# Start-up path: the zero tile for the TensorE warm-up matmuls and the early Sqrt table load, with its SBUF overlay

A Trainium2 kernel in raw Bass, reviewed for correctness before it was run.

## The reference

~~~python
import jax, jax.numpy as jnp
from jax import lax
import numpy as np
D_MODEL = 1024
BATCH = 1
SEQ = 512
DEPTH = 2
SB_HEAD_DIM = 64
SB_HEADS = D_MODEL // 128
SB_WIDTH = SB_HEADS * SB_HEAD_DIM
BLOCK_Q = 128
RET_HEADS = D_MODEL // 256
RET_QK_DIM = 128
RET_V_DIM = 2 * RET_QK_DIM
RET_QK_WIDTH = RET_HEADS * RET_QK_DIM
RET_V_WIDTH = RET_HEADS * RET_V_DIM
RET_CHUNK = 128
ROPE_BASE = 10000.0
SPLIT_SIZES = (SB_WIDTH, SB_WIDTH, SB_WIDTH,
               RET_QK_WIDTH, RET_QK_WIDTH, RET_V_WIDTH,
               RET_V_WIDTH,
               2 * D_MODEL)
IN_COLS = sum(SPLIT_SIZES)
SPLIT_POINTS = tuple(int(v) for v in np.cumsum(SPLIT_SIZES)[:-1])
D_FF = ((8 * D_MODEL // 3 + 127) // 128) * 128
CONV_WIDTH = 3
EPS = 1e-6
kernel_name = "hybrid_stickbreaking_retention_convffn"
def rms_norm(x, g):
    xf = x.astype(jnp.float32)
    y = xf * lax.rsqrt(jnp.mean(xf * xf, axis=-1, keepdims=True) + EPS)
    return (y * g.astype(jnp.float32)).astype(x.dtype)
def rotary(t, pos):
    half = t.shape[-1] // 2
    inv = ROPE_BASE ** (-jnp.arange(half, dtype=jnp.float32) / half)
    ang = pos[:, None] * inv[None, :]
    cos = jnp.cos(ang)[None, :, None, :]
    sin = jnp.sin(ang)[None, :, None, :]
    t = t.astype(jnp.float32)
    t1, t2 = t[..., :half], t[..., half:]
    return jnp.concatenate([t1 * cos - t2 * sin, t1 * sin + t2 * cos], axis=-1)
def stick_breaking_attention(q, k, v):
    S = q.shape[2]
    scale = q.shape[-1] ** -0.5
    outs = []
    for i in range(S // BLOCK_Q):
        end = (i + 1) * BLOCK_Q
        qs = q[:, :, i * BLOCK_Q:end]
        kk, vv = k[:, :, :end], v[:, :, :end]
        z = jnp.einsum('bhqd,bhkd->bhqk', qs, kk).astype(jnp.float32) * scale
        t_idx = i * BLOCK_Q + jnp.arange(BLOCK_Q)[:, None]
        s_idx = jnp.arange(end)[None, :]
        mask = s_idx < t_idx
        log_keep = jnp.where(mask, jax.nn.log_sigmoid(-z), 0.0)
        suffix = lax.cumsum(log_keep, axis=3, reverse=True) - log_keep
        a = jnp.where(mask, jnp.exp(jax.nn.log_sigmoid(z) + suffix), 0.0)
        outs.append(jnp.einsum('bhqk,bhkd->bhqd', a, vv.astype(jnp.float32)))
    return jnp.concatenate(outs, axis=2)
def retention_chunkwise(q, k, v, log_gamma):
    B, H, S, dk = q.shape
    dv = v.shape[-1]
    C = RET_CHUNK
    nC = S // C
    qc = q.reshape(B, H, nC, C, dk)
    kc = k.reshape(B, H, nC, C, dk)
    vc = v.reshape(B, H, nC, C, dv)
    pos = jnp.arange(C, dtype=jnp.float32)
    lg = log_gamma[:, None, None]
    diff = pos[:, None] - pos[None, :]
    decay = jnp.where(diff >= 0, jnp.exp(jnp.maximum(diff, 0.0) * lg), 0.0)
    scores = jnp.einsum('bhcnd,bhcmd->bhcnm', qc, kc) * decay[None, :, None]
    inner = jnp.einsum('bhcnm,bhcme->bhcne', scores, vc)
    zeta = jnp.exp((C - 1 - pos)[None, :] * log_gamma[:, None])
    xi = jnp.exp((pos + 1)[None, :] * log_gamma[:, None])
    chunk_decay = jnp.exp(C * log_gamma)[None, :, None, None]
    kv = jnp.einsum('bhcmd,bhcme->cbhde', kc * zeta[None, :, None, :, None], vc)
    def step(state, kv_c):
        return state * chunk_decay + kv_c, state
    _, prev_states = lax.scan(step, jnp.zeros((B, H, dk, dv), jnp.float32), kv)
    cross = jnp.einsum('bhcnd,cbhde->bhcne', qc, prev_states) * xi[None, :, None, :, None]
    return (inner + cross).reshape(B, H, S, dv)
def head_group_norm(o, g):
    mu = jnp.mean(o, axis=-1, keepdims=True)
    var = jnp.mean(jnp.square(o - mu), axis=-1, keepdims=True)
    y = (o - mu) * lax.rsqrt(var + EPS)
    B, S = o.shape[:2]
    return y.reshape(B, S, -1) * g.astype(jnp.float32)
def hybrid_mixer(x, norm_g, w_in, b_gate, sb_w_out, ret_norm_g, ret_w_out, w_o):
    B, S, _ = x.shape
    h = rms_norm(x, norm_g)
    proj = h @ w_in
    q_sb, k_sb, v_sb, q_r, k_r, v_r, g_r, gates = jnp.split(proj, SPLIT_POINTS, axis=-1)
    def heads(t, n):
        return t.reshape(B, S, n, -1).transpose(0, 2, 1, 3)
    o_sb = stick_breaking_attention(heads(q_sb, SB_HEADS), heads(k_sb, SB_HEADS), heads(v_sb, SB_HEADS))
    o_sb = o_sb.transpose(0, 2, 1, 3).reshape(B, S, SB_WIDTH).astype(x.dtype)
    y_a = o_sb @ sb_w_out
    pos = jnp.arange(S, dtype=jnp.float32)
    qr = rotary(q_r.reshape(B, S, RET_HEADS, RET_QK_DIM), pos).transpose(0, 2, 1, 3)
    kr = (rotary(k_r.reshape(B, S, RET_HEADS, RET_QK_DIM), pos) * RET_QK_DIM ** -0.5).transpose(0, 2, 1, 3)
    vr = heads(v_r, RET_HEADS).astype(jnp.float32)
    log_gamma = jnp.log1p(-jnp.exp2(-5.0 - jnp.arange(RET_HEADS, dtype=jnp.float32)))
    o_r = retention_chunkwise(qr, kr, vr, log_gamma).transpose(0, 2, 1, 3)
    o_r = head_group_norm(o_r, ret_norm_g) * jax.nn.silu(g_r.astype(jnp.float32))
    y_b = o_r.astype(x.dtype) @ ret_w_out
    gate = jax.nn.sigmoid((gates + b_gate).astype(jnp.float32))
    g_a, g_b = gate[..., :D_MODEL], gate[..., D_MODEL:]
    merged = (g_a * y_a.astype(jnp.float32) + g_b * y_b.astype(jnp.float32)).astype(x.dtype)
    return merged @ w_o
def conv_ffn(x, norm_g, w_up, conv_w, conv_b, w_down):
    h = rms_norm(x, norm_g)
    a, b = jnp.split(h @ w_up, 2, axis=-1)
    a = lax.conv_general_dilated(a, conv_w[:, None, :], window_strides=(1,),
                                 padding=[(CONV_WIDTH - 1, 0)],
                                 dimension_numbers=('NWC', 'WIO', 'NWC'),
                                 feature_group_count=D_FF) + conv_b
    return (jax.nn.silu(a) * b) @ w_down
def setup_inputs(seed: int = 0) -> dict:
    key = jax.random.key(seed)
    ks = jax.random.split(key, 16)
    f32 = jnp.float32
    def dense(k, shape, fan_in):
        return jax.random.normal(k, shape, f32) * fan_in ** -0.5
    def gain(k, shape):
        return 1.0 + 0.02 * jax.random.normal(k, shape, f32)
    return {
        "x": jax.random.normal(ks[0], (BATCH, SEQ, D_MODEL), f32),
        "attn_norm": gain(ks[1], (DEPTH, D_MODEL)),
        "w_in": dense(ks[2], (DEPTH, D_MODEL, IN_COLS), D_MODEL),
        "b_gate": 0.02 * jax.random.normal(ks[3], (DEPTH, 2 * D_MODEL), f32),
        "sb_w_out": dense(ks[4], (DEPTH, SB_WIDTH, D_MODEL), SB_WIDTH),
        "ret_norm": gain(ks[5], (DEPTH, RET_V_WIDTH)),
        "ret_w_out": dense(ks[6], (DEPTH, RET_V_WIDTH, D_MODEL), RET_V_WIDTH),
        "w_o": dense(ks[7], (DEPTH, D_MODEL, D_MODEL), D_MODEL),
        "ffn_norm": gain(ks[8], (DEPTH, D_MODEL)),
        "w_up": dense(ks[9], (DEPTH, D_MODEL, 2 * D_FF), D_MODEL),
        "conv_w": dense(ks[10], (DEPTH, CONV_WIDTH, D_FF), CONV_WIDTH),
        "conv_b": 0.02 * jax.random.normal(ks[11], (DEPTH, D_FF), f32),
        "w_down": dense(ks[12], (DEPTH, D_FF, D_MODEL), D_FF),
        "final_norm": gain(ks[13], (D_MODEL,)),
    }
def reference(x, attn_norm, w_in, b_gate, sb_w_out, ret_norm, ret_w_out, w_o,
              ffn_norm, w_up, conv_w, conv_b, w_down, final_norm):
    for l in range(DEPTH):
        x = x + hybrid_mixer(x, attn_norm[l], w_in[l], b_gate[l], sb_w_out[l],
                             ret_norm[l], ret_w_out[l], w_o[l]).astype(x.dtype)
        x = x + conv_ffn(x, ffn_norm[l], w_up[l], conv_w[l], conv_b[l], w_down[l]).astype(x.dtype)
    return rms_norm(x, final_norm)
_drawn_inputs = setup_inputs
def setup_inputs(seed=0):
    import zlib
    import numpy as np
    out = dict(_drawn_inputs(seed))
    spreads = {}
    factors = {'b_gate': 8.0, 'ret_norm': 5.769, 'ffn_norm': 2.809, 'conv_b': 3.518, 'final_norm': 2.749}
    for name, (base, spread) in spreads.items():
        noise = np.random.default_rng([zlib.crc32(name.encode()), seed]).standard_normal(out[name].shape)
        drawn = base * np.exp(spread * noise) if base else spread * noise
        out[name] = __import__('jax').numpy.asarray(drawn.astype(out[name].dtype))
    for name, factor in factors.items():
        out[name] = (out[name] * factor).astype(out[name].dtype)
    return out
~~~

## The kernel before

This version read memory that it had not written, or went out of bounds:

~~~text
RuntimeError: Attempt to read data for sbuf tensor warm_97 (id: 54) accessed memory that's potentially conflicting with
  - warm_f_96 (line 86, 
~~~

Parts that the change does not touch are left out, as marked.

~~~python
from contextlib import ExitStack
import concourse.bass as bass
from concourse import mybir
ALU = mybir.AluOpType
ACT = mybir.ActivationFunctionType
F32 = mybir.dt.float32
F32R = mybir.dt.float32r
BF16 = mybir.dt.bfloat16
P = 128
S = 512
D = 1024
DEPTH = 2
KT = D // P
TT = S // P
SB_HEADS = 8
SB_PAIRS = SB_HEADS // 2
RET_HEADS = 4
FT = 22
EPS = 1e-6
RING = 4
SLAB = 1024
AHEAD = 3
V_SLABS = 12
IN_UNITS = 20
# ... lines 25 to 29 left out
SLABS = DOWN0 + FT
SLOT_USES = [(SLABS - s + RING - 1) // RING for s in range(RING)]
WO_TILE = 2 * (IN_UNITS + 8)
UP_TILE = WO_TILE + 8
DOWN_TILE = UP_TILE + 2 * FT
TILES = DOWN_TILE + 8
TILE_CREDIT = 8
SLOT_CREDIT = RING
PAR_ATTN, PAR_FFN, PAR_RET, PAR_BG, PAR_CONV = 0, 8, 16, 24, 40
NPAR = PAR_CONV + 4 * FT
BLK = {0: 0, 1: 512, 3: 896, 2: 1024}
WIDTH = {c: S - P * c for c in range(TT)}
ECOLS = 1280
DECS = 2 * S + RET_HEADS
CHUNK_DECAY = [(1.0 - 2.0 ** (-5 - r)) ** P for r in range(RET_HEADS)]
QK_AT = {17 + 3 * h if h else 16: h for h in range(SB_HEADS)}
TURN_AT = {19 + 3 * h: h for h in range(SB_HEADS)}
PV_AT = {20 + 3 * h: h for h in range(SB_HEADS)}
RA_AT = {42 + 3 * r: r for r in range(RET_HEADS)}
RB_AT = {43 + 3 * r: r for r in range(RET_HEADS)}
RC_AT = {44 + 3 * r: r for r in range(RET_HEADS)}
RT_AT = {45 + 3 * r if r < RET_HEADS - 1 else 55: r for r in range(RET_HEADS)}
NORM1_AT = 3
GR_TILE, GATE_TILE = 16, 24
SILU_AT = 42
SIGMOID_AT = {46: range(0, 10), 51: range(10, 16)}
DVE_OUT = 6
EARLY = 2
HALF = SLAB // 2
WARM_UP = 8
def unit_at(i):
    if V_SLABS <= i < YA0 and (i - V_SLABS) % 2 == 1:
        j = (i - V_SLABS) // 2
        for kind, first, n in (("qk", 0, 4), ("rot", 4, 4), ("gr", 8, 4), ("gate", 12, 8)):
            if first <= j < first + n:
                return kind, j - first, j
    if YA0 <= i < YB0:
        return "ya", i - YA0, IN_UNITS + i - YA0
    if YB0 <= i < WO0 and (i - YB0) % 2 == 1:
        return "yb", (i - YB0) // 2, IN_UNITS + 4 + (i - YB0) // 2
    if WO0 <= i < UP0 and (i - WO0) % 2 == 1:
        return "wo", (i - WO0) // 2, IN_UNITS + 8 + (i - WO0) // 2
    return None
def trunk(nc, xt, wts, par, consts, rope, decay, out):
    with ExitStack() as ctx:
        def sem(name):
            return ctx.enter_context(nc.semaphore(name))
        at = [(nc.sbuf_base + 31) // 32 * 32]
        def sb(name, shape, dt, where=None):
            n = 1
            for s in shape[1:]:
                n *= s
            size = n * {BF16: 2, mybir.dt.uint8: 1}.get(dt, 4)
            if where is None:
                where = at[0]
                at[0] += (size + 31) // 32 * 32
            return nc.alloc_sbuf_tensor_at(name, shape, dt, offset=where)
        K = 1024
        x = sb("x", [P, KT, S], F32)
        u_hi = sb("u_hi", [P, KT, S], F32R)
        u_lo = sb("u_lo", [P, KT, S], F32R)
        w_hi = sb("w_hi", [P, RING, SLAB], F32R)
        ring_at = at[0]
        w_raw = sb("w_raw", [P, RING, SLAB], F32)
        w_lo = sb("w_lo", [P, RING, SLAB], F32R, ring_at)
        rinv = sb("rinv", [P, S], F32)
        pars = sb("pars", [P, DEPTH * NPAR + KT], F32)
        cst = sb("cst", [P, 3, P], F32)
        idf, onesf, halff = cst[:, 0, :], cst[:, 1, :], cst[:, 2, 0:TT]
        epsw = cst[:, 2, TT:2 * TT]
        epsf = cst[:, 2, TT:TT + 1]
        mark = sb("mark", [P, ECOLS], mybir.dt.uint8)
        live = sb("live", [P, P], BF16)
        rcol = sb("rcol", [P, TT], F32)
        stats = sb("stats", [P, TT, 6], F32)
        scratch = sb("scratch", [P, TT], F32)
        mv = sb("mv", [P, TT, 2], F32)
        rstd = sb("rstd", [P, 2, TT], F32)
        M = at[0]
        QK, VS, RQK, VR_, SG_, G_ = M, M + 16 * K, M + 32 * K, M + 48 * K, M + 64 * K, M + 80 * K
        TMP = M + 112 * K
        q2 = sb("q2", [P, SB_HEADS, S], F32R, QK)
        k2 = sb("k2", [P, SB_HEADS, S], F32R, G_)
        q_lo = sb("q_lo", [P, SB_PAIRS, S], F32R, G_ + 22 * K)
        qk_tmp = sb("qk_tmp", [P, 2, S], F32, SG_ + 8 * K)
        osb = sb("osb", [P, SB_PAIRS, 2, S], F32R, QK)
        otmp = sb("otmp", [P, S], F32, G_ + 30 * K)
        v2 = sb("v2", [P, TT, SB_HEADS, 2, 64], F32R, VS)
        dec = sb("dec", [P, DECS], F32, VS)
        fade = dec[:, 0:S].rearrange("p (r t) -> p r t", r=RET_HEADS)
        xi = dec[:, S:2 * S].rearrange("p (r t) -> p r t", r=RET_HEADS)
        zeta = dec[:, 2 * S:DECS]
        k_t = sb("k_t", [P, TT - 1, P], F32, VS + 5 * K)
        q_x = sb("q_x", [P, TT - 1, P], F32, VS + 7 * K)
        state = sb("state", [P, TT - 1, 256], F32, VS + 9 * K)
        qk_r = sb("qk_r", [P, RET_HEADS, 2, S], F32, RQK)
        or_hi = sb("or_hi", [P, KT, S], F32R, RQK)
        v_r = sb("v_r", [P, RET_HEADS, TT, 256], F32, VR_)
        or_lo = sb("or_lo", [P, KT, S], F32R, VR_)
        sg = sb("sg", [P, KT, S], F32, SG_)
        cs = sb("cs", [P, 2, S], F32, SG_)
        rtmp = sb("rtmp", [P, 2, S], F32, SG_ + 4 * K)
        gate = sb("gate", [P, 2 * KT, S], F32, G_)
        m_lo = sb("m_lo", [P, KT, S], F32R, G_)
        m_hi = sb("m_hi", [P, KT, S], F32R, G_ + 16 * K)
        att = sb("att", [P, ECOLS], F32, TMP)
        beta = sb("beta", [P, ECOLS], F32, G_ + 16 * K)
        sp_hi = sb("sp_hi", [P, ECOLS], F32R, G_ + 16 * K)
        sp_lo = sb("sp_lo", [P, ECOLS], F32R, TMP)
        ynorm = sb("ynorm", [P, TT, 256], F32, TMP + 5 * K)
        g_hi = sb("g_hi", [P, FT, S], F32R, M)
        g_lo = sb("g_lo", [P, FT, S], F32R, M + 44 * K)
        ca = sb("ca", [P, 2, S + 8], F32, M + 88 * K)
        cb_at = M + 88 * K + 8 * (S + 8)
        cb = sb("cb", [P, 2, S], F32, cb_at)
        cc = sb("cc", [P, 2, S], F32, cb_at + 4 * K)
        warm_f = sb("warm_f", [P, 256], F32, TMP + 5 * K)
        warm = sb("warm", [P, 512], BF16, TMP + 5 * K)
        sq = sb("sq", [P, S], F32, TMP)
        ssum = sb("ssum", [P, S], F32, TMP + 2 * K)
        assert TMP + 9 * K <= nc.sbuf_usable_end, (TMP + 9 * K, nc.sbuf_usable_end)
        ps = ctx.enter_context(nc.psum_tensor("ps", [P, 8, 512], F32))
        psf = ps[:, :, :].rearrange("p b n -> p (b n)")
        E0 = 4 * 512
        s_x = [sem(f"s_x{k}") for k in range(KT)]
        s_par = sem("s_par")
        s_cst = sem("s_cst")
        s_dec = sem("s_dec")
        s_cc = sem("s_cc")
        s_warm = sem("s_warm")
        s_head = sem("s_head")
        s_head_hi = sem("s_head_hi")
        s_head_lo = sem("s_head_lo")
        s_u0 = sem("s_u0")
        s_first = sem("s_first")
        s_land = [sem(f"s_land{s}") for s in range(RING)]
        s_hi = sem("s_hi")
        s_lo = sem("s_lo")
        s_free = sem("s_free")
        s_part = sem("s_part")
        s_tile = sem("s_tile")
        s_vt = sem("s_vt")
        s_sq = sem("s_sq")
        s_nrm = sem("s_nrm")
        s_rt = sem("s_rt")
        s_r = sem("s_r")
        s_uh = sem("s_uh")
        s_ul = sem("s_ul")
        s_cs = sem("s_cs")
        s_csr = sem("s_csr")
        s_rot = sem("s_rot")
        s_qh = sem("s_qh")
        s_qd = [sem(f"s_qd{g}") for g in range(2)]
        s_ql = sem("s_ql")
        s_vl = sem("s_vl")
        s_ah = sem("s_ah")
        s_al = sem("s_al")
        s_qk = sem("s_qk")
        s_keep = sem("s_keep")
        s_beta = sem("s_beta")
        s_live = sem("s_live")
        s_scan = sem("s_scan")
        s_a = sem("s_a")
        s_turn = sem("s_turn")
        s_pv = sem("s_pv")
        s_ot = sem("s_ot")
        s_os = sem("s_os")
        s_oh = sem("s_oh")
        s_ol = sem("s_ol")
        s_s = sem("s_s")
        s_sd = sem("s_sd")
        s_kt = sem("s_kt")
        s_ktc = sem("s_ktc")
        s_qx = sem("s_qx")
        s_kv = sem("s_kv")
        s_st1 = sem("s_st1")
        s_st = sem("s_st")
        s_o = sem("s_o")
        s_bn = sem("s_bn")
        s_rs = sem("s_rs")
        s_y = sem("s_y")
        s_t = sem("s_t")
        s_gr = sem("s_gr")
        s_of = sem("s_of")
        s_orh = sem("s_orh")
        s_orl = sem("s_orl")
        s_gate = sem("s_gate")
        s_m = sem("s_m")
        s_mh = sem("s_mh")
        s_ml = sem("s_ml")
        s_zero = sem("s_zero")
        s_c1 = sem("s_c1")
        s_cv = sem("s_cv")
        s_c2 = sem("s_c2")
        s_gf = sem("s_gf")
        s_gh = sem("s_gh")
        s_gl = sem("s_gl")
        s_fsq = sem("s_fsq")
        s_gx = sem("s_gx")
        s_fin = sem("s_fin")
        s_finp = sem("s_finp")
        s_out = sem("s_out")
# ... lines 232 to 255 left out
                with sp.Fori(1, SLABS // RING) as r:
                    for j in range(RING):
                        sp.wait_ge(s_free, l * SLABS + r * RING + j + 1)
                        load(l, j, r * RING + j)
                for i in range(SLABS // RING * RING, SLABS):
                    sp.wait_ge(s_free, l * SLABS + i + 1)
                    load(l, i % RING, i)
            for k in range(DVE_OUT):
                sp.wait_ge(s_fin, k + 1)
                sp.dma_start(out[k], gate[:, k, :]).then_inc(s_out, 16)
            sp.wait_ge(s_out, 16 * DVE_OUT)
        @block.gpsimd
        def _(pool):
            def sum_squares(count, tile_of, tiles=KT):
                for k in range(tiles):
                    pool.wait_ge(s_x[k], 16)
                    pool.wait_ge(s_tile, tile_of(k))
                    dst = ssum if k == 0 else sq
                    if k > 0:
                        pool.wait_ge(s_sq, count + 2 * k - 1)
                    nc.gpsimd.tensor_tensor(dst[:], x[:, k, :], x[:, k, :], ALU.mult).then_inc(s_sq, 1)
                    if k > 0:
                        pool.wait_ge(s_sq, count + 2 * k)
                        nc.gpsimd.tensor_tensor(ssum[:], ssum[:], sq[:], ALU.add).then_inc(s_sq, 1)
            pool.wait_ge(s_x[3], 16)
            pool.dma_start(cst[:], consts[:, 0:3, :]).then_inc(s_cst, 16)
            pool.dma_start(gate[:, 0, 0:2 * P].rearrange("p (a b) -> p a b", a=2), consts[:, 3:5, :]).then_inc(s_cst, 16)
            for k in range(1, KT):
                pool.wait_ge(s_first, k + 1)
                if k > 1:
                    pool.wait_ge(s_sq, k - 1)
                nc.gpsimd.tensor_tensor(ssum[:], gate[:, KT, :] if k == 1 else ssum[:], gate[:, KT + k, :],
                                        ALU.add).then_inc(s_sq, 1 if k < KT - 1 else 9)
            pool.wait_ge(s_cst, 32)
            nc.gpsimd.tensor_copy(live[:], gate[:, 0, P:2 * P]).then_inc(s_cc, 1)
            nc.gpsimd.memset(mark[:], 0).then_inc(s_cc, 1)
            pool.wait_ge(s_cc, 2)
            for c in range(TT):
                nc.gpsimd.tensor_copy(mark[:, BLK[c] + WIDTH[c] - P:BLK[c] + WIDTH[c]], gate[:, 0, 0:P]).then_inc(s_cc, 1)
            for l in range(DEPTH):
                if l > 0:
                    sum_squares(l * 30, lambda k: l * TILES + k + 1)
                for h in range(SB_HEADS):
                    pool.wait_ge(s_beta, l * 8 + h + 1)
                    for c in range(TT):
                        o = BLK[c] + WIDTH[c]
                        nc.gpsimd.tensor_tensor(beta[:, o - P:o], beta[:, o - P:o], live[:], ALU.mult).then_inc(s_live, 1)
                for r in range(RET_HEADS):
                    n = 4 * 2 * r + 8
                    pool.wait_ge(s_bn, l * 32 + n)
                    nc.gpsimd.tensor_tensor(rstd[:, 0, :], mv[:, :, 1], epsw, ALU.add).then_inc(s_rs, 1)
                    pool.wait_ge(s_rs, l * 8 + 2 * r + 1)
                    nc.gpsimd.tensor_tensor(rstd[:, 1, :], rstd[:, 0, :], halff, ALU.pow).then_inc(s_rs, 1)
                sum_squares(l * 30 + 15, lambda k: l * TILES + TILE_CREDIT + WO_TILE + k + 1)
            sum_squares(DEPTH * 30, lambda k: DEPTH * TILES + k + 1, 4)
            for k in (4, 5):
                pool.wait_ge(s_fsq, k - 3)
                pool.wait_ge(s_sq, DEPTH * 30 + 3 + k)
                nc.gpsimd.tensor_tensor(ssum[:], ssum[:], gate[:, KT + k, :], ALU.add).then_inc(s_sq, 1)
            pool.wait_ge(s_gx, KT - DVE_OUT)
            pool.wait_ge(s_r, DEPTH * 3 + 1)
            for k in range(DVE_OUT, KT):
                nc.gpsimd.tensor_tensor(gate[:, k, :], gate[:, k, :], rinv[:], ALU.mult).then_inc(s_finp, 1)
            for k in range(DVE_OUT, KT):
                pool.wait_ge(s_finp, k - DVE_OUT + 1)
                pool.dma_start(out[k], gate[:, k, :]).then_inc(s_outp, 16)
            pool.wait_ge(s_outp, 16 * (KT - DVE_OUT))
        @block.scalar
        def _(act):
            def split_hi(l, i, g=0):
                s = i % RING
                act.wait_ge(s_land[s], l * (16 * SLOT_USES[s]) + g * 16 + 16 * (i // RING + 1))
                nc.scalar.activation(w_hi[:, s, :], w_raw[:, s, :], ACT.Copy).then_inc(s_hi, 1)
            def slab_done(l, i, g=0):
                act.wait_ge(s_free, l * SLABS + g * 4 + (i + 1 + SLOT_CREDIT))
            def root(l, n):
                act.wait_ge(s_cst, 32)
                act.wait_ge(s_nrm, l * 3 + n + 1)
                if n == 0:
                    nc.scalar.activation(rcol[:], ps[:, 2, 0:TT], ACT.Sqrt, bias=epsf, scale=1.0 / D).then_inc(s_rt, 1)
                else:
                    nc.scalar.activation(rinv[:], ps[:, 3 if n == 1 else 4, :], ACT.Sqrt, bias=epsf,
                                         scale=1.0 / D).then_inc(s_rt, 1)
            act.dma_start(pars[:], par).then_inc(s_par, 16)
            act.wait_ge(s_warm, 1)
            nc.scalar.activation(rcol[:, 0:1], warm_f[:, 0:1], ACT.Sqrt)
            def u_high(k, gain):
                nc.scalar.activation(u_hi[:, k, :], x[:, k, :], ACT.Copy, scale=gain).then_inc(s_uh, 1)
            def o_high(l, h):
                b, p = 64 * (h % 2), h // 2
                act.wait_ge(s_os, l * 8 + h + 1)
                nc.scalar.activation(osb[b:b + 64, p, 0, :], otmp[b:b + 64, :], ACT.Copy).then_inc(s_oh, 1)
            def square(k):
                nc.scalar.activation(gate[:, KT + k, :], x[:, k, :], ACT.Square).then_inc(s_first, 1)
            act.wait_ge(s_head, 16)
            nc.scalar.activation(w_hi[:, 0, 0:HALF], w_raw[:, 0, 0:HALF], ACT.Copy).then_inc(s_head_hi, 1)
            act.wait_ge(s_par, 16)
            act.wait_ge(s_x[1], 16)
            u_high(1, pars[:, PAR_ATTN + 1:PAR_ATTN + 2])
            act.wait_ge(s_land[0], 16)
            nc.scalar.activation(w_hi[:, 0, HALF:SLAB], w_raw[:, 0, HALF:SLAB], ACT.Copy).then_inc(s_hi, 1)
            act.wait_ge(s_x[0], 16)
            for l in range(DEPTH):
                if l == 0:
                    for i in range(1, RING):
                        if i < AHEAD:
                            split_hi(l, i)
                        for k in (2 * i, 2 * i + 1):
                            act.wait_ge(s_x[k], 16)
                            u_high(k, pcol(l, PAR_ATTN + k))
                        for k in (2 * i - 2, 2 * i - 1):
                            square(k)
                    for k in (KT - 2, KT - 1):
                        square(k)
                else:
                    split_hi(l, 0)
                    for k in range(EARLY, KT):
                        act.wait_ge(s_tile, l * TILES + k + 1)
                        u_high(k, pcol(l, PAR_ATTN + k))
                        if k - EARLY + 1 < AHEAD:
                            split_hi(l, k - EARLY + 1)
                act.dma_start(cs[:], rope).then_inc(s_cs, 16)
                for i in range(UP0):
                    if i == NORM1_AT:
                        root(l, 0)
                        root(l, 1)
                    if i in (3, 7, 11):
                        g = i // 4
                        slab_done(l, i)
                        if g == 0:
                            act.wait_ge(s_r, l * 3 + 1)
                        for tt in range(TT):
                            bank = (0 if g == 1 else 4) + tt
                            if g == 0:
                                dst = v2[:, tt, :, 0, :]
                                src = ps[:, bank, :].rearrange("p (h e) -> p h e", h=SB_HEADS)
                            else:
                                dst = v_r[:, 2 * g - 2:2 * g, tt, :]
                                src = ps[:, bank, :].rearrange("p (h e) -> p h e", h=2)
                            nc.scalar.activation(dst, src, ACT.Copy, scale=rcol[:, tt:tt + 1]).then_inc(s_vt, 1)
                    if i in TURN_AT:
                        h = TURN_AT[i]
                        act.wait_ge(s_turn, l * 8 + h + 1)
                        nc.scalar.activation(sp_hi[:], psf[:, E0:E0 + ECOLS], ACT.Copy).then_inc(s_ah, 1)
                    if i in PV_AT:
                        h = PV_AT[i]
                        b, p = 64 * (h % 2), h // 2
                        act.wait_ge(s_pv, l * 8 + h + 1)
                        nc.scalar.activation(otmp[b:b + 64, :], ps[64 - b:128 - b, 7, :], ACT.Copy).then_inc(s_ot, 1)
                        if h == SB_HEADS - 1:
                            act.dma_start(dec[:], decay).then_inc(s_dec, 16)
                            o_high(l, h)
                    if i in RA_AT:
                        r = RA_AT[i]
                        act.wait_ge(s_dec, l * 16 + 16)
                        act.wait_ge(s_kt, l * 4 + r + 1)
                        nc.scalar.activation(k_t[:].rearrange("p c d -> p (c d)"), ps[:, 5, 0:3 * P], ACT.Copy,
                                             scale=zeta[:, r:r + 1]).then_inc(s_ktc, 1)
                    if i in RB_AT:
                        r = RB_AT[i]
                        act.wait_ge(s_kv, l * 4 + r + 1)
                        nc.scalar.activation(state[:, 0, :], ps[:, 5, 0:256], ACT.Copy).then_inc(s_st1, 1)
                    if i in RT_AT:
                        r = RT_AT[i]
                        for e in range(2):
                            act.wait_ge(s_of, l * 8 + 2 * r + e + 1 + 1)
                            nc.scalar.activation(or_hi[:, 2 * r + e, :], sg[:, 2 * r + e, :], ACT.Copy).then_inc(s_orh, 1)
                    u = unit_at(i)
                    if u:
                        kind, j, n = u
                        for t in range(2):
                            if kind == "qk":
                                hi, p = (q2, k2)[j % 2], 2 * (j // 2) + t
                                act.wait_ge(s_tile, l * TILES + TILE_CREDIT + 2 * n + t + 1)
                                for b in (0, 64):
                                    nc.scalar.activation(hi[b:b + 64, 2 * p + b // 64, :], qk_tmp[b:b + 64, t, :], ACT.Copy).then_inc(s_qh, 1)
                            if kind == "yb":
                                act.wait_ge(s_m, l * 8 + 2 * j + t + 1)
                                nc.scalar.activation(m_hi[:, 2 * j + t, :], gate[:, 2 * j + t, :], ACT.Copy).then_inc(s_mh, 1)
                            if kind == "wo":
                                act.wait_ge(s_tile, l * TILES + TILE_CREDIT + 2 * n + t + 1)
                                u_high(2 * j + t, pcol(l, PAR_FFN + 2 * j + t))
                        if kind == "qk" and j % 2 == 0:
                            act.wait_ge(s_qh, l * 16 + 4 * j + 4)
                            for b in (0, 64):
                                heads = q2[:, 2 * j:2 * j + 4, :].rearrange("p (t e) s -> p t e s", e=2)[:, :, b // 64, :]
                                act.dma_start(heads[64 - b:128 - b].bitcast(F32), heads[b:b + 64].bitcast(F32)).then_inc(s_qd[j // 2], 16)
                    split_hi(l, i + AHEAD)
                    if i in QK_AT:
                        h = QK_AT[i]
                        act.wait_ge(s_qk, l * 8 + h + 1)
                        nc.scalar.activation(beta[:], psf[:, E0:E0 + ECOLS], ACT.Sigmoid).then_inc(s_beta, 1)
                        nc.scalar.activation(att[:], psf[:, E0:E0 + ECOLS], ACT.Sigmoid, scale=-1.0).then_inc(s_keep, 1)
                        if h > 0:
                            o_high(l, h - 1)
                    if i == SILU_AT:
                        for k in range(KT):
                            act.wait_ge(s_tile, l * TILES + TILE_CREDIT + GR_TILE + k + 1)
                            nc.scalar.activation(sg[:, k, :], sg[:, k, :], ACT.Silu).then_inc(s_gr, 1)
                    if i in SIGMOID_AT:
                        for k in SIGMOID_AT[i]:
                            act.wait_ge(s_tile, l * TILES + TILE_CREDIT + GATE_TILE + k + 1)
                            nc.scalar.activation(gate[:, k, :], gate[:, k, :], ACT.Sigmoid,
                                                 bias=pcol(l, PAR_BG + k)).then_inc(s_gate, 1)
                root(l, 2)
                with act.Fori(0, FT // 2) as g:
                    for j in range(4):
                        split_hi(l, UP0 + j + AHEAD, g)
                        if j % 2 == 1:
                            h = j // 2
                            n = UP_TILE + 2 * h
                            act.wait_ge(s_tile, l * TILES + g * 4 + (TILE_CREDIT + n + 1))
                            f = g * 2 + h
                            nc.scalar.activation(cc[:, h, :], ca[:, h, 2:2 + S], ACT.Identity,
                                                 scale=pars[:, bass.ds(l * NPAR + g * 8 + (PAR_CONV + 4 * h + 2), 1)],
                                                 bias=pars[:, bass.ds(l * NPAR + g * 8 + (PAR_CONV + 4 * h + 3), 1)]).then_inc(s_c1, 1)
                            act.wait_ge(s_cv, l * (2 * FT) + g * 4 + (2 * h + 2))
                            nc.scalar.activation(cc[:, h, :], cc[:, h, :], ACT.Silu).then_inc(s_c2, 1)
                            act.wait_ge(s_gf, l * FT + g * 2 + (h + 1))
                            nc.scalar.activation(g_hi[:, bass.ds(f, 1), :], cb[:, h:h + 1, :], ACT.Copy).then_inc(s_gh, 1)
                for i in range(DOWN0, SLABS):
                    if i + AHEAD < SLABS:
                        split_hi(l, i + AHEAD)
                    if i == DOWN0 + 10 and l + 1 < DEPTH:
                        for k in range(EARLY):
                            act.wait_ge(s_tile, l * TILES + TILE_CREDIT + DOWN_TILE + k + 1)
                            u_high(k, pcol(l + 1, PAR_ATTN + k))
            for k in range(4, KT):
                act.wait_ge(s_tile, DEPTH * TILES + k + 1)
                nc.scalar.activation(gate[:, KT + k, :], x[:, k, :], ACT.Square).then_inc(s_fsq, 1)
            act.wait_ge(s_nrm, DEPTH * 3 + 1)
            nc.scalar.activation(rinv[:], ps[:, 4, :], ACT.Sqrt, bias=epsf, scale=1.0 / D).then_inc(s_rt, 1)
        @block.vector
        def _(dve):
            def split_lo(l, i, g=0):
                s = i % RING
                dve.wait_ge(s_hi, l * SLABS + g * 4 + (i + 1))
                nc.vector.tensor_tensor(w_lo[:, s, :], w_raw[:, s, :], w_hi[:, s, :].bitcast(F32), ALU.subtract).then_inc(s_lo, 1)
            def slab_done(l, i, g=0):
                dve.wait_ge(s_free, l * SLABS + g * 4 + (i + 1 + SLOT_CREDIT))
            def u_low(count, k, gain):
                dve.wait_ge(s_uh, count + k + 1)
                nc.vector.scalar_tensor_tensor(out=u_lo[:, k, :], in0=x[:, k, :], scalar=gain, in1=u_hi[:, k, :].bitcast(F32),
                                               op0=ALU.mult, op1=ALU.subtract).then_inc(s_ul, 1)
            def o_low(l, h):
                b, p = 64 * (h % 2), h // 2
                dve.wait_ge(s_oh, l * 8 + h + 1)
                nc.vector.tensor_tensor(osb[b:b + 64, p, 1, :], otmp[b:b + 64, :], osb[b:b + 64, p, 0, :].bitcast(F32),
                                        ALU.subtract).then_inc(s_ol, 1)
            def last_tile(l):
                dve.wait_ge(s_free, l * SLABS + SLOT_CREDIT)
                nc.vector.tensor_tensor(x[:, KT - 1, :], x[:, KT - 1, :], ps[:, 3, :], ALU.add).then_inc(s_tile, 1)
            nc.vector.memset(warm_f[:], 0.0).then_inc(s_warm, 1)
            nc.vector.sem_inc(s_tile, TILE_CREDIT)
            nc.vector.sem_inc(s_ol, 1)
            nc.vector.sem_inc(s_of, 1)
            nc.vector.sem_inc(s_gl, 1)
            nc.vector.sem_inc(s_uh, 1)
            dve.wait_ge(s_par, 16)
            dve.wait_ge(s_x[0], 16)
            gain0 = pars[:, PAR_ATTN:PAR_ATTN + 1]
            nc.vector.tensor_scalar(u_hi[:, 0, :], x[:, 0, :], gain0, None, ALU.mult).then_inc(s_u0, 1)
            dve.wait_ge(s_u0, 1)
            u_low(0, 0, gain0)
            dve.wait_ge(s_head_hi, 1)
            nc.vector.tensor_tensor(w_lo[:, 0, 0:HALF], w_raw[:, 0, 0:HALF], w_hi[:, 0, 0:HALF].bitcast(F32),
                                    ALU.subtract).then_inc(s_head_lo, 1)
            dve.wait_ge(s_x[1], 16)
            u_low(0, 1, pars[:, PAR_ATTN + 1:PAR_ATTN + 2])
            dve.wait_ge(s_hi, 1)
            nc.vector.tensor_tensor(w_lo[:, 0, HALF:SLAB], w_raw[:, 0, HALF:SLAB], w_hi[:, 0, HALF:SLAB].bitcast(F32),
                                    ALU.subtract).then_inc(s_lo, 1)
            for l in range(DEPTH):
                if l == 0:
                    for i in range(1, RING):
                        if i < AHEAD:
                            split_lo(l, i)
                        for k in (2 * i, 2 * i + 1):
                            dve.wait_ge(s_x[k], 16)
                            u_low(l * 16, k, pcol(l, PAR_ATTN + k))
                else:
                    split_lo(l, 0)
                    for k in range(EARLY, KT):
                        if k == KT - 1:
                            last_tile(l)
                        u_low(l * 16, k, pcol(l, PAR_ATTN + k))
                        if k - EARLY + 1 < AHEAD:
                            split_lo(l, k - EARLY + 1)
                for i in range(UP0):
                    if i == NORM1_AT:
                        dve.wait_ge(s_rt, l * 3 + 1)
                        nc.vector.reciprocal(rcol[:], rcol[:]).then_inc(s_r, 1)
                        dve.wait_ge(s_rt, l * 3 + 2)
                        nc.vector.reciprocal(rinv[:], rinv[:]).then_inc(s_r, 1)
                        dve.wait_ge(s_r, l * 3 + 2)
                        dve.wait_ge(s_cs, l * 16 + 16)
                        for a in range(2):
                            nc.vector.tensor_tensor(cs[:, a, :], cs[:, a, :], rinv[:], ALU.mult).then_inc(s_csr, 1)
                    if i == 3:
                        for tt in range(TT):
                            dve.wait_ge(s_vt, l * 12 + tt + 1)
                            src = ps[:, 4 + tt, :].rearrange("p (h e) -> p h e", h=SB_HEADS)
                            nc.vector.scalar_tensor_tensor(out=v2[:, tt, :, 1, :], in0=src, scalar=rcol[:, tt:tt + 1],
                                                           in1=v2[:, tt, :, 0, :].bitcast(F32), op0=ALU.mult,
                                                           op1=ALU.subtract).then_inc(s_vl, 1)
                    if i in TURN_AT:
                        dve.wait_ge(s_ah, l * 8 + TURN_AT[i] + 1)
                        nc.vector.tensor_tensor(sp_lo[:], psf[:, E0:E0 + ECOLS], sp_hi[:].bitcast(F32), ALU.subtract).then_inc(s_al, 1)
                    if i in PV_AT:
                        h = PV_AT[i]
                        b, p = 64 * (h % 2), h // 2
                        dve.wait_ge(s_ot, l * 8 + h + 1)
                        nc.vector.tensor_tensor(otmp[b:b + 64, :], ps[b:b + 64, 7, :], otmp[b:b + 64, :], ALU.add).then_inc(s_os, 1)
                        if h == SB_HEADS - 1:
                            o_low(l, h)
                    if i in RT_AT:
                        r = RT_AT[i]
                        dve.wait_ge(s_t, l * 4 + r + 1)
                        dve.wait_ge(s_gr, l * 8 + 8)
                        for e in range(2):
                            k = 2 * r + e
                            nc.vector.scalar_tensor_tensor(out=sg[:, k, :], in0=ps[:, 6 + e, :], scalar=pcol(l, PAR_RET + k),
                                                           in1=sg[:, k, :], op0=ALU.mult, op1=ALU.mult).then_inc(s_of, 1)
                        for e in range(2):
                            k = 2 * r + e
                            dve.wait_ge(s_orh, l * 8 + k + 1)
                            nc.vector.tensor_tensor(or_lo[:, k, :], sg[:, k, :], or_hi[:, k, :].bitcast(F32),
                                                    ALU.subtract).then_inc(s_orl, 1)
                    if i in RA_AT:
                        r = RA_AT[i]
                        dve.wait_ge(s_dec, l * 16 + 16)
                        dve.wait_ge(s_s, l * 4 + r + 1)
                        nc.vector.tensor_tensor(att[:, 0:S].rearrange("p (c t) -> p c t", c=TT),
                                                ps[:, 4, :].rearrange("p (c t) -> p c t", c=TT),
                                                fade[:, r:r + 1, :].broadcast_to([P, TT, P]), ALU.mult).then_inc(s_sd, 1)
                        nc.vector.tensor_tensor(q_x[:], qk_r[:, r, 0, P:S].rearrange("p (c t) -> p c t", c=TT - 1),
                                                xi[:, r:r + 1, :].broadcast_to([P, TT - 1, P]), ALU.mult).then_inc(s_qx, 1)
                    if i in RB_AT:
# ... lines 594 to 746 left out
        def _(pe):
# ... lines 748 to 855 left out
            nc.tensor.sem_inc(s_free, SLOT_CREDIT)
            pe.wait_ge(s_warm, 1)
            for _ in range(WARM_UP):
                nc.tensor.matmul(ps[:, 7, :], warm[:, 0:P], warm[:], start=True, stop=True)
            head_slab()
            for l in range(DEPTH):
# ... lines 862 to 992 left out
def kernel(x, attn_norm, w_in, b_gate, sb_w_out, ret_norm, ret_w_out, w_o,
# ... lines 994 to 1050 left out
    aps = [nc.dram_tensor(n, a.shape, mybir.dt.from_np(a.dtype), kind="ExternalInput").ap() for n, a in arrays.items()]
    out = nc.dram_tensor("out", (KT, P, S), F32, kind="ExternalOutput").ap()
# ... lines 1053 to 1057 left out
~~~

## The change

While the first weights and activations are still in flight, VectorE clears a small bf16 tile. TensorE runs eight throw-away matmuls on it into PSUM bank 7 to raise its clock, and ScalarE takes one Sqrt of it to load that activation table early. The tile is now declared once, as `warm`, and the memset, the matmuls and the Sqrt all use that name. The separate fp32 overlay `warm_f` at the same address is gone.

~~~diff
--- before.py
+++ after.py
@@ -142,9 +142,8 @@
         ca = sb("ca", [P, 2, S + 8], F32, M + 88 * K)
         cb_at = M + 88 * K + 8 * (S + 8)
         cb = sb("cb", [P, 2, S], F32, cb_at)
         cc = sb("cc", [P, 2, S], F32, cb_at + 4 * K)
-        warm_f = sb("warm_f", [P, 256], F32, TMP + 5 * K)
         warm = sb("warm", [P, 512], BF16, TMP + 5 * K)
         sq = sb("sq", [P, S], F32, TMP)
         ssum = sb("ssum", [P, S], F32, TMP + 2 * K)
         assert TMP + 9 * K <= nc.sbuf_usable_end, (TMP + 9 * K, nc.sbuf_usable_end)
@@ -337,9 +336,9 @@
                     nc.scalar.activation(rinv[:], ps[:, 3 if n == 1 else 4, :], ACT.Sqrt, bias=epsf,
                                          scale=1.0 / D).then_inc(s_rt, 1)
             act.dma_start(pars[:], par).then_inc(s_par, 16)
             act.wait_ge(s_warm, 1)
-            nc.scalar.activation(rcol[:, 0:1], warm_f[:, 0:1], ACT.Sqrt)
+            nc.scalar.activation(rcol[:, 0:1], warm[:, 0:1], ACT.Sqrt)
             def u_high(k, gain):
                 nc.scalar.activation(u_hi[:, k, :], x[:, k, :], ACT.Copy, scale=gain).then_inc(s_uh, 1)
             def o_high(l, h):
                 b, p = 64 * (h % 2), h // 2
@@ -504,9 +503,9 @@
                                         ALU.subtract).then_inc(s_ol, 1)
             def last_tile(l):
                 dve.wait_ge(s_free, l * SLABS + SLOT_CREDIT)
                 nc.vector.tensor_tensor(x[:, KT - 1, :], x[:, KT - 1, :], ps[:, 3, :], ALU.add).then_inc(s_tile, 1)
-            nc.vector.memset(warm_f[:], 0.0).then_inc(s_warm, 1)
+            nc.vector.memset(warm[:], 0.0).then_inc(s_warm, 1)
             nc.vector.sem_inc(s_tile, TILE_CREDIT)
             nc.vector.sem_inc(s_ol, 1)
             nc.vector.sem_inc(s_of, 1)
             nc.vector.sem_inc(s_gl, 1)
~~~

## The check

The check is the build for the chip, then a run in the instruction-level simulator with its race detector on. The run must end, and the outputs must be finite and agree with the reference within bounds. The ways it can end:

A. it passes
B. a data race: two accesses to the same memory (SBUF, PSUM or DRAM) that nothing orders, a PSUM bank conflict among them
C. a semaphore race: a wait that different increments can meet, or an increment or clear that is not ordered with a wait and can change what the wait sees
D. deadlock or hang: instructions wait on each other for ever, whether the build finds the cycle, the simulator stops, or the run times out
E. NaN or inf turns up in an output or on the way
F. wrong values: finite, but they differ from the reference by more than the check allows
G. a read of memory that was never written or still holds another tile's data, or an access out of bounds
H. the build refuses the kernel: no space, an operand or instruction that the hardware rules do not allow, or a check of the builder such as low-precision accumulation
I. the chip stops the program with an error

## The review, before the run

**The reported fault.** Before the change, `memset(warm_f[:])` wrote the bytes and `matmul(ps[:, 7, :], warm[:, 0:P], warm[:])` read them through another tensor at the same offset. Now `nc.vector.memset(warm[:], 0.0)` writes all 512 bf16 columns on 128 partitions. PE reads columns 0:512 and ACT reads column 0, both inside that write. No visible line still names `warm_f`.

**Overlap at TMP+5K.**
- `warm` covers TMP+5K to TMP+6K.
- `att` and `sp_lo` are 1280 × 4 = 5120 bytes from TMP, so they end exactly at TMP+5K.
- `sq` and `ssum` end at TMP+4K, and `gate` ends at TMP.
- Only `ynorm` shares the bytes. Its use in the retention phase comes after long chains through PE and ACT, both of which read `warm` first in their own program order.

**Ordering of the first accesses.** The memset carries `.then_inc(s_warm, 1)`, and PE and ACT each do `wait_ge(s_warm, 1)`. There is one increment and two waiters of the same value, with no reset. DVE waits for nothing before the memset, so no cycle arises.

**rcol.** The dummy Sqrt writes `rcol[:, 0:1]` without an increment, and `root(l, 0)` writes `rcol` again on ACT. Between them runs ACT squares (`s_first`), Pool adds (`s_sq`), the PE norm (`s_nrm`), then `act.wait_ge(s_nrm, ...)`. The early write is therefore ordered, provided a later ACT increment covers earlier ACT instructions. `rcol` is read only after `s_rt`.

**Bank 7.** The eight matmuls each have start and stop set and output 512 fp32, which is one bank. Nothing reads the result. The V projection writes that bank later on the same in-order engine. No visible ACT or DVE access to bank 7 comes before that projection.

**Dtypes and values.** A bf16 input to an fp32 activation output is legal, and bf16 by bf16 into fp32 PSUM is legal. Sqrt(0) and 0·0 are finite.

**Start-up code not exercised by the earlier stop.** The old failure came at the very beginning, so the rest of the start deserves counting.
- `s_uh`: one DVE credit plus ACT's `u_high` for k = 1..7 gives 8. Each later norm adds 8, which matches `l * 16 + k + 1`. DVE's waits follow its own credit, so the mixed incrementers cannot mislead them.
- `s_sq`: Pool's first sum gives 6 × 1 + 9 = 15. The next sum starts at count 15 and the first waits are 16 and 17, both reachable. The last sum starts at 60, reaches 67, and the waits for k = 4, 5 are 67 and 68.
- `s_first`: eight squares against waits 2..8.
- `s_hi` and `s_lo`: the second half of slab 0 makes 1, and slab 1 waits for 2.
- `s_head_hi` orders `w_hi[:, 0, 0:HALF]` before the in-place subtraction over `w_raw`; the second half lies in other bytes.
- `s_free`: credit 4 and wait `i + 1` mean slab `i - 4` is done.

**Reuse of gate.** Squares sit in `gate[:, 8:16]`, later overlaid by `beta`, `q_lo` and `otmp`. The `s_sq` and `s_nrm` chain orders Pool's reads before ACT's overlays.

**Least trust.** The `live` and `mark` copies read `gate[:, 0, 0:2 * P]` after Pool's last `s_sq` increment. `k2`, at the same base, is first written by ACT at `i == 15`. Only a wait on `s_cc` can order these, and it is not in the lines shown. The full `s_uh` waits and `head_slab` on PE are also not shown. This belongs to the surrounding kernel rather than the edit, but the earlier run stopped too soon to vouch for it.

The edit itself closes its fault and adds no instruction or wait. The remaining risk is in code past the old stopping point.

Chances: A 70, B 10, C 5, D 3, E 1, F 4, G 5, H 1, I 1.

Forecast: A.

## The result

The version failed with a data race.

~~~text
RaceCondition: Single-core race (core 0)
WRITE(k2_66) without proper synchronization with prior op READ(gate_83) which is Pool instruction #15, but this WRITE is only synchronized with Pool instructions through #14.
Prior Instruction I-254 :  PL TensorCopy wait:S[s_cst]>=32 out=[dt.bfloat16@live_59_set:[[128, 128], [1, 128]]] in=[dt.float32@gate_83_set+128:[[8192, 128], [1, 128]]]  update:S[s_cc]++1
Current Instruction I-644 : ACT Activation wait:S[s_tile]>=11 out=[dt.float32r@k2_66_set:[[4096, 64], [1, 512]]] in=[dt.float32@qk_tmp_68_set:[[1024, 64], [1, 512]], 0, 1, 0] func=ActivationFunctionType.Copy  update:S[s_qh]++1
~~~

## The repair

A later version passed the same check. Against the failing version:

~~~diff
--- before.py
+++ after.py
@@ -420,18 +420,19 @@
                             act.wait_ge(s_of, l * 8 + 2 * r + e + 1 + 1)
                             nc.scalar.activation(or_hi[:, 2 * r + e, :], sg[:, 2 * r + e, :], ACT.Copy).then_inc(s_orh, 1)
                     u = unit_at(i)
                     if u:
                         kind, j, n = u
                         for t in range(2):
                             if kind == "qk":
                                 hi, p = (q2, k2)[j % 2], 2 * (j // 2) + t
                                 act.wait_ge(s_tile, l * TILES + TILE_CREDIT + 2 * n + t + 1)
+                                act.wait_ge(s_cc, 2 + TT)
                                 for b in (0, 64):
                                     nc.scalar.activation(hi[b:b + 64, 2 * p + b // 64, :], qk_tmp[b:b + 64, t, :], ACT.Copy).then_inc(s_qh, 1)
                             if kind == "yb":
                                 act.wait_ge(s_m, l * 8 + 2 * j + t + 1)
                                 nc.scalar.activation(m_hi[:, 2 * j + t, :], gate[:, 2 * j + t, :], ACT.Copy).then_inc(s_mh, 1)
                             if kind == "wo":
                                 act.wait_ge(s_tile, l * TILES + TILE_CREDIT + 2 * n + t + 1)
                                 u_high(2 * j + t, pcol(l, PAR_FFN + 2 * j + t))
                         if kind == "qk" and j % 2 == 0:
~~~

## Why

**Two names for the same bytes.** `gate` and `k2` are both allocated at `G_`. At start-up Pool loads two 128-column constants into `gate[:, 0, 0:2 * P]`, which is bytes 0 to 1023 of each partition row at `G_`. It then reads them five times:
- once in `nc.gpsimd.tensor_copy(live[:], gate[:, 0, P:2 * P]).then_inc(s_cc, 1)`;
- four times in the loop that copies `gate[:, 0, 0:P]` into `mark`.

`k2[:, 0, :]` is 512 fp32 columns, bytes 0 to 2047 of the same row, so it covers both constants.

**Which write collides.** The tool shows an ACT Copy into `k2` at offset 0 on 64 partitions, waiting for `s_tile>=11`. The wait is `l * TILES + TILE_CREDIT + 2 * n + t + 1`. With l = 0 and a credit of 8, the value 11 gives n = 1 and t = 0. `unit_at` yields j = 1 at i = 15, so the target is `(q2, k2)[j % 2]` = `k2` with p = 0, and offset 0 means b = 0.

**What ACT knows of Pool by then.** Completion of the copies is signalled only by `s_cc`, and no line of the ACT block waits on `s_cc`. `root` waits for `s_cst`, but that shows only that the constants have landed, not that Pool has read them.

ACT's other link appears to be `s_nrm`, through Pool's `s_sq`; the PE lines between them are left out. The last `s_sq` increment before the copies is on the final `ssum` add, immediately before the `live` copy in Pool's order. That fits the message: ACT is ordered after Pool instruction #14, while the `live` copy is #15. Pool's next other signal is `s_live`. It needs `s_beta`, which ACT raises only from i = 16, after the write.

**Relation to the edit.** The edit touches only `warm`. The racing lines are the same before and after it. The earlier version stopped at the read of `warm`, and with that removed the run went far enough to reach this race. Whether the earlier version would have raised it past that point is not run.

**The repair.** `act.wait_ge(s_cc, 2 + TT)` is placed ahead of every qk copy. `TT` is 4, so the value is 6. Pool raises `s_cc` once for `live`, once for the `mark` memset and four times for the `mark` copies, 6 in all. Since 6 is the full total, the wait holds only when all five reads of `gate` are done, including the four that the message did not name.

This is a cure: it adds the missing edge from reader to overwriter. It makes no cycle. Before these copies Pool waits on `s_x`, `s_first`, its own `s_sq`, `s_cst` and `s_cc`, and ACT issues its squares before the loop over `i`.

Of the ACT writes behind this line, the one that needs the wait is `k2[0:64, 0, :]`. The line also guards `q2`, which lies at `QK`, and the other heads and trips. There it is not needed for these bytes. In layer 1 it is already met, because `s_cc` is raised only at start-up. The rest of the hunk is context.

**Not settled.** The DVE, PE and SP lines left out may wait on `s_cc` somewhere. The message shows only that no such wait reached ACT before this write.

## On a chip

It could: the Trainium skill's page "Trainium Architecture — The Big Picture" says that engines run in parallel, are ordered only by semaphores, and that unsynced access to the same memory is a real hazard, so a late Pool copy would put K values into `live` or `mark` in place of the constants. By the code Pool's copies come right after the start-up adds, while ACT's write waits for work at slab 15, so the bad order looks unlikely; nothing shown measures it on a chip.

## The review in hindsight

The review named the cause exactly, then chose another letter. It wrote that `live` and `mark` read `gate[:, 0, 0:2 * P]`, that `k2` "is first written by ACT at `i == 15`", and that "Only a wait on `s_cc` can order these, and it is not in the lines shown." It then gave B 10 and forecast A.

The unchecked step was to assume that the left-out lines held that wait early enough. The ACT and Pool blocks are printed in full, and neither gives ACT an edge from `s_cc`. An ordering could come only through DVE, PE or SP, parts of which are left out, if one of them waited on `s_cc` before a signal that ACT had waited on by i = 15.

There was a hint against that. `live` is read by Pool itself. `mark` has `ECOLS` columns like `att` and `beta`, so its reader probably belongs to the score phase, and `QK_AT` starts that phase at i = 16. A wait placed naturally beside that reader would come after the `k2` write. The left-out lines kept this from being certain, but 10 was too low.

The sentence "The `s_sq` and `s_nrm` chain orders Pool's reads before ACT's overlays" was written of the squares and is right for them; it does not reach the copies, which come after the last `s_sq` increment of the start-up.

## What to carry to other kernels

When a buffer borrows another's bytes for start-up constants, list every reader of the constants and find the semaphore that its completion raises. Then check that the engine which next writes those bytes waits, directly or through a chain, for the full count. A wait for the load, or for an earlier instruction of the reading engine, does not cover a later read. When an edit removes an early stop, review the code behind that stop as if it had never run.
